# A change to a kernel

A Trainium2 kernel in raw Bass. Each change is traced through the code before it is run; then its result is given, and at the end why.

## The inputs

From the reference program:

~~~python
D_MODEL = 1024
BATCH = 1
SEQ = 256
DEPTH = 4
GRID_W = 64
CTX_LEN = 256
N_MIXERS = 3
N_CONV_LAYERS = (DEPTH + 2) // 3
N_SSM_LAYERS = (DEPTH + 1) // 3
N_ATTN_LAYERS = DEPTH // 3
DEEPNORM_ALPHA = (2 * DEPTH) ** 0.25
DEEPNORM_BETA = (8 * DEPTH) ** -0.25
LN_EPS = 1e-5
RMS_EPS = 1e-6
CONV_WIDTH = 31
SSM_D_INNER = 2 * D_MODEL
SSM_HEAD_DIM = 64
SSM_HEADS = SSM_D_INNER // SSM_HEAD_DIM
SSM_GROUPS = 8
SSM_HPG = SSM_HEADS // SSM_GROUPS
SSM_STATE = 128
SSM_CONV_WIDTH = 5
SSM_CHUNK = 128
SSM_BC = SSM_GROUPS * SSM_STATE
SSM_XBC = SSM_D_INNER + 2 * SSM_BC
SSM_IN = SSM_D_INNER + SSM_XBC + 2 * SSM_HEADS
ATTN_HEAD_DIM = 64
ATTN_HEADS = D_MODEL // ATTN_HEAD_DIM
ATTN_KV_HEADS = 4
ATTN_Q_PER_KV = ATTN_HEADS // ATTN_KV_HEADS
ATTN_QKV = (ATTN_HEADS + 2 * ATTN_KV_HEADS) * ATTN_HEAD_DIM
ATTN_BLOCK = 128
ROPE_THETA = 10000.0
FFN_HIDDEN = -(-8 * D_MODEL // (3 * 256)) * 256
F32 = jnp.float32
kernel_name = "hybrid_conv_ssd_gqa_diffusion_trunk"
~~~

The reference program's inputs, by name, type and shape:

~~~text
x: float32 [1, 256, 1024]
c: float32 [1, 1024]
ctx: float32 [1, 256, 1024]
c_ctx: float32 [1024]
ada_w: float32 [4, 1024, 6144]
ada_b: float32 [4, 6144]
ln_mix_g: float32 [4, 1024]
ln_mix_b: float32 [4, 1024]
ln_ffn_g: float32 [4, 1024]
ln_ffn_b: float32 [4, 1024]
ffn_w1: float32 [4, 1024, 2816]
ffn_w3: float32 [4, 1024, 2816]
ffn_w2: float32 [4, 2816, 1024]
conv_pw1_w: float32 [2, 1024, 2048]
conv_pw1_b: float32 [2, 2048]
conv_dw_w: float32 [2, 31, 1024]
conv_dw_b: float32 [2, 1024]
conv_norm_g: float32 [2, 1024]
conv_norm_b: float32 [2, 1024]
conv_pw2_w: float32 [2, 1024, 1024]
conv_pw2_b: float32 [2, 1024]
ssm_in_w: float32 [1, 1024, 6208]
ssm_conv_w: float32 [1, 5, 4096]
ssm_conv_b: float32 [1, 4096]
ssm_a_log: float32 [1, 64]
ssm_dt_bias: float32 [1, 64]
ssm_d: float32 [1, 32]
ssm_norm_g: float32 [1, 2048]
ssm_out_w: float32 [1, 2048, 1024]
attn_qkv_w: float32 [1, 1024, 1536]
attn_q_norm: float32 [1, 64]
attn_k_norm: float32 [1, 64]
attn_out_w: float32 [1, 1024, 1024]
~~~

## The kernel

This version passes the check below. Parts that the changes do not touch are left out, as marked.

~~~python
from contextlib import ExitStack
import numpy as np
import concourse.bass as bass
from concourse import mybir
F32 = mybir.dt.float32
F32R = mybir.dt.float32r
ALU = mybir.AluOpType
ACT = mybir.ActivationFunctionType
P = 128
D = 1024
KT = D // P
SEG = 256
N = 2 * SEG
DEPTH = 4
MIX, FFN = 0, 1
# ... lines 16 to 19 left out
VW = SEG + 2 * PAD
FH = -(-8 * D // (3 * 256)) * 256
HT = FH // P
# ... lines 23 to 26 left out
HD = 64
CW = 5
XW = SEG + CW - 1
CH = 128
NC = N // CH
PE_TAPS = {0: 6, 3: 11}
CONV_LAYERS, SSM_LAYER, ATTN_LAYER = (0, 3), 1, 2
UNIT = 8 * P
CHUNKS = 6 * D // N
# ... lines 36 to 43 left out
NORMS = [("conv", 0), (MIX, 0), (FFN, 0), (MIX, 1), (FFN, 1), (MIX, 2), (FFN, 2), ("conv", 3), (MIX, 3), (FFN, 3)]
OPERANDS = [((MIX, 0), 8), (("conv", 0), 8), ((FFN, 0), 8), ((MIX, 1), 8), (("ssm", 1), 16), ((FFN, 1), 8), ((MIX, 2), 8),
            (("attn", 2), 8), ((FFN, 2), 8), ((MIX, 3), 8), (("conv", 3), 8), ((FFN, 3), 8)]
X_BASE = {key: sum(n for _, n in OPERANDS[:i]) for i, (key, _) in enumerate(OPERANDS)}
def params():
    at, out = 0, {}
    for name, width in (
# ... lines 51 to 53 left out
        + [("ada_b", DEPTH * 96), ("sconv", 32 * (CW + 1)), ("snorm", 16), ("sskip", 16), ("dt_b", 1), ("a_log", 1),
           ("qk_g", 10), ("eps_ln", 1), ("eps_rms", 1), ("one", 1)]
    ):
        out[name] = (at, width)
        at += width
    return out, at
PAR, NPAR = params()
CST = {"ident": 0, "mask_f": 128, "mask_b": 256, "sel": 384}
NCST = 386
ATT = {"rot": NCST, "headmean": NCST + 128, "cos": NCST + 256, "sin": NCST + 512}
NATT = 768
def program(nc, xT, condT, par_d, cst_d, adaw, wstream, out_d, layers=DEPTH):
    root = ExitStack()
    with root:
# ... lines 68 to 78 left out
        cst = sb("cst_sb", [P, NCST])
# ... lines 80 to 86 left out
        act_tmp = sb("act_tmp", [P, 2, N])
# ... lines 88 to 92 left out
        bank = [root.enter_context(nc.psum_tensor(f"bank{i}", [P, N], F32)) for i in range(8)]
# ... lines 94 to 99 left out
        with ExitStack() as s:
            sb("conv_offset", [P, HT * SEG + 2 * UNIT], F32, s)
# ... lines 102 to 128 left out
        with ExitStack() as s:
            att = sb("att", [P, NATT], F32, s)
            kv = sb("kv", [P, 4, N], F32, s)
            q = sb("q", [P, 8 * SEG], F32, s)
            vtok = sb("vtok", [P, NC, 4 * HD], F32, s)
            qcur = sb("qcur", [P, 2, SEG], F32, s)
# ... lines 135 to 216 left out
        att_landed = sem("att_landed")
        qkv_free = sem("qkv_free")
        qkv_done = sem("qkv_done")
        vt_done = sem("vt_done")
        vt_read = sem("vt_read")
        hsq_ready = sem("hsq_ready")
        hms_done = sem("hms_done")
        hrs_ready = sem("hrs_ready")
        hn_ready = sem("hn_ready")
        rot_done = sem("rot_done")
# ... lines 227 to 235 left out
        STATES = ((6, 0), (6, 1), (7, 0), (3, 0), (3, 1), (7, 1))
        def unit_done(n):
            return 2 + n + 1
        def segs(L):
            return (0, 1) if L < ATTN_LAYER else (1,)
        def first(L):
            return segs(L)[0] * SEG
        def tok(L):
            return slice(first(L), N)
        WIDE = ffn_base(ATTN_LAYER)
        def ring(n):
            return 2 if n < WIDE else 4
        def split_slot(n):
# ... lines 249 to 251 left out
            at = HT * SEG + (u - 2) * UNIT
            return hidh[:, at:at + UNIT], hidl[:, at:at + UNIT]
        def col(name, k, width=1):
            at = PAR[name][0]
            return par[:, at + k:at + k + width]
        def modc(L, m, k, c):
            at = (m * KT + k) * 2 + c
            return mod[:, L % 2, at:at + 1]
# ... lines 260 to 263 left out
        LEAD_IN = {(which, L): 0 if which == FFN and L + 1 == SSM_LAYER else 2 for which in (MIX, FFN) for L in range(DEPTH)}
# ... lines 265 to 267 left out
        def _(sp):
            sp.dma_start(condraw[:, :, :], condT).then_inc(cond_landed, 16)
            for c in range(EARLY):
                sp.dma_start(ada_early[:, c, :, :], adaw[c, :, :, :]).then_inc(early_landed[c], 16)
                if c == 0:
                    sp.dma_start(cst[:, :], cst_d[:, 0:NCST]).then_inc(par_landed, 16)
# ... lines 274 to 282 left out
            with sp.Fori(1, whole // 4) as i:
# ... lines 284 to 287 left out
            for k in range(KT):
                sp.wait_ge(h_ready, k + 1)
                if layers == DEPTH:
                    sp.dma_start(out_d[:, k, :], h[:, k, SEG:N]).then_inc(out_landed, 16)
# ... lines 292 to 295 left out
        def _(pool):
# ... lines 297 to 301 left out
            for a, b in ((0, min(WIDE, used)), (WIDE, used)):
                if b - a >= 8:
                    with pool.Fori(0, (b - a) // 4) as i:
# ... lines 305 to 310 left out
        def _(act):
# ... lines 312 to 318 left out
            def high_part(base, g=0, stride=4):
                hi, _ = split_slot(base)
                n = g * stride + base
                act.wait_ge(raw_landed[base % 4], g * (4 * stride) + 16 * (base // 4 + 1))
                back = 2 if base < WIDE + 2 else 4
                act.wait_ge(split_free, n + (3 - back))
                act.activation(hi, raw[:, base % 4, :], ACT.Copy).then_inc(hi_ready, 1)
            def high_parts(a, b):
                b = min(b, used)
                for a, b in ((a, min(b, WIDE)), (max(a, WIDE), b)):
                    if b - a >= 8:
                        with act.Fori(0, (b - a) // 4) as i:
                            for c in range(4):
                                high_part(a + c, i)
                        a += (b - a) // 4 * 4
                    for n in range(a, b):
                        high_part(n)
            def first_residual():
                for k in range(KT):
                    act.wait_ge(x_ready, k + 1)
                    for c in range(2):
                        t = slice(c * SEG, (c + 1) * SEG)
                        ins = act.activation(h[:, k, t], h[:, k, t], ACT.Identity, scale=ALPHA, bias=gbias[:, k, c:c + 1])
                    ins.then_inc(ah_ready, 1)
            def squares(kind, L, src, tiles):
                li = NORMS.index((kind, L))
                for m in tiles:
# ... lines 346 to 350 left out
                    act.activation(act_tmp[:, m % 2, tok(L)], src(m), ACT.Square).then_inc(sq_ready, 1)
            def inverse_deviation(kind, L):
                act.wait_ge(var_ready, NORMS.index((kind, L)) + 1)
                act.activation(rs[:, tok(L)], tmp[:, 1, tok(L)], ACT.Ln, bias=col("eps_ln", 0))
                act.drain()
                act.activation(rs[:, tok(L)], rs[:, tok(L)], ACT.Exp, scale=-0.5).then_inc(rstd_ready, 1)
            def post_norm(L, which, a, end):
                li = NORMS.index((which, L))
                src = lambda m: h[:, m, tok(L)]
# ... lines 360 to 364 left out
                high_parts(a, early)
                squares(which, L, src, range(4))
                high_parts(early, early + 1)
                squares(which, L, src, range(4, KT))
                inverse_deviation(which, L)
                final = which == FFN and L == layers - 1
# ... lines 371 to 374 left out
                if final:
                    for k in range(KT):
                        act.wait_ge(u_ready, KT * li + k + 1)
                        act.activation(src(k), src(k), ACT.Identity, scale=col(f"ln_ffn_g{L}", k),
                                       bias=col(f"ln_ffn_b{L}", k)).then_inc(h_ready, 1)
                    return
                x0 = X_BASE[(FFN, L) if which == MIX else (MIX, L + 1)]
                for k in range(KT):
                    act.wait_ge(u_ready, KT * li + k + 1)
                    for c in segs(L):
                        t = slice(c * SEG, (c + 1) * SEG)
                        ins = act.activation(act_tmp[:, k % 2, t], h[:, k, t], ACT.Identity,
# ... lines 387 to 391 left out
                    if k == 2:
                        high_parts(early + 1, end + ring(end))
                    if k in (5, 7) and LEAD_IN[which, L]:
                        high_part(end + ring(end) + (k == 7))
                next_residual(KT - 1)
            def conv_mixer(L):
                j = CONV_LAYERS.index(L)
                act.preload_act_table_set("sigmoid_and_others")
                def pair(g, skip=0):
                    for c in range(skip, 3):
                        high_part(mix_base(L) + ring(mix_base(L)) + c, g)
                    for p in range(2):
# ... lines 404 to 408 left out
                        act.activation(act_tmp[:, p, tok(L)], bank[2 * p + 1][:, tok(L)], ACT.Sigmoid,
                                       bias=par[:, bass.ds(g * 2 + (PAR[f"pw1_b{j}"][0] + KT + p), 1)]
                                       ).then_inc(cgate_done[L], 1)
                    high_part(mix_base(L) + ring(mix_base(L)) + 3, g)
                    for p in range(2):
                        act.wait_ge(cpair_free[L], g * 2 + p + 3)
                        for i in range(PE_TAPS[L]):
                            w = par[:, bass.ds(g * (2 * (TAPS + 1)) + (p * (TAPS + 1) + PAR[f"dw{j}"][0] + i), 1)]
# ... lines 417 to 423 left out
                pair(0, LEAD_IN[FFN, L - 1] if L else 0)
                with act.Fori(1, 4) as g:
# ... lines 426 to 432 left out
                for m in range(KT):
                    act.wait_ge(u_ready, KT * li + m + 1)
                    z = cz[:, m * n:(m + 1) * n]
                    act.activation(z, z, ACT.Silu, scale=col(f"cn_g{j}", m), bias=col(f"cn_b{j}", m)
                                   ).then_inc(silu_ready, 1)
                lead = mix_base(L) + 16 + ring(mix_base(L))
                if L == 0:
                    high_parts(lead, lead + 2)
# ... lines 441 to 444 left out
            def ffn(L):
                act.preload_act_table_set("silu_and_others")
                lead = ring(ffn_base(L))
                if L + 1 < layers:
                    c0 = CHUNKS * (L + 1)
                def group(g, skip=0):
                    for c in range(skip, 2):
                        high_part(ffn_base(L) + lead + c, g)
                    if L + 1 < layers:
                        load_ada(g + (c0 + 1), 0, g * 2 + (2 * c0 + 1))
                        load_ada(g + (c0 + 1), 1, g * 2 + (2 * c0 + 2))
                    high_part(ffn_base(L) + lead + 2, g)
                    for p in range(2):
                        if p == 0:
                            act.wait_ge(pair_done[L], g + 1)
                        else:
                            act.wait_ge(split_free, unit_done(ffn_base(L) + g * 4 + 3))
                        act.wait_ge(pair_free[L], g * 2 + p + 1)
                        act.activation(act_tmp[:, p, tok(L)], bank[2 * p][:, tok(L)], ACT.Silu
                                       ).then_inc(gate_done[L], 1)
                    high_part(ffn_base(L) + lead + 3, g)
                group(0, LEAD_IN[MIX, L])
                with act.Fori(1, FG) as g:
                    group(g)
                post_norm(L, FFN, ffn_base(L) + 4 * FG + lead, ffn_base(L) + FFN_UNITS)
            def ssm_project(q, role):
# ... lines 471 to 474 left out
                else:
                    r = role - 2
                    act.activation(xraw[:, r, :, 2:2 + SEG], half(bank[r % 2][:, :]), ACT.Copy).then_inc(proj_read, 1)
# ... lines 478 to 480 left out
            def ssm_group(it, gg):
                g = it * 2 + gg
                last = isinstance(it, int) and gg == 1
                base = mix_base(SSM_LAYER) + 7 + 6 * gg
                def decay(n):
# ... lines 486 to 489 left out
                    act.activation(act_tmp[:, n % 2, :], bank[(2, 4, 5)[n % 3]][:, :], ACT.Exp).then_inc(e_ready, 1)
                def unit(role):
# ... lines 492 to 495 left out
                    high_part(base + r, it, 12)
# ... lines 497 to 517 left out
            def ssm_mixer():
                b = mix_base(SSM_LAYER)
                t = lambda i: yall[0:64, i * N:(i + 1) * N]
                high_part(b + 2)
# ... lines 522 to 524 left out
                act.activation(t(3), t(2), ACT.Ln, bias=col("one", 0)[0:64, :]).then_inc(dt_log, 1)
                act.activation(t(9)[:, 0:1], col("a_log", 0)[0:64, :], ACT.Exp).then_inc(a_ready, 1)
                def project(q):
                    ssm_project(q, q + 1)
                    high_part(b + q + 2)
# ... lines 530 to 532 left out
                for c in range(NC):
                    cols = slice(c * CH, (c + 1) * CH)
                    for rows, end in ((slice(0, 32), (c + 1) * CH - 1), (slice(32, 64), c * CH)):
                        ins = act.activation(t(7)[rows, cols], cum[rows, cols], ACT.Exp, scale=-1.0,
# ... lines 537 to 546 left out
                act.activation(tokq[:, 3, :, :], bank[3][:, 256:512].rearrange("p (c h) -> p c h", c=NC), ACT.Exp
                               ).then_inc(tot_ready, 1)
                with act.Fori(0, GROUPS // 2 - 1) as it:
                    ssm_group(it, 0)
                    ssm_group(it, 1)
                ssm_group(GROUPS // 2 - 1, 0)
                ssm_group(GROUPS // 2 - 1, 1)
                act.preload_act_table_set("natural_log_exp_and_others")
                act.wait_ge(yg_ready, 2 * GROUPS)
                def squares_of(g):
                    if g >= 2:
                        act.wait_ge(gsq_used, g - 1)
                    for e in range(2):
                        act.activation(gsq[:, g % 2, e, :], yall[:, (2 * g + e) * N:(2 * g + e + 1) * N], ACT.Square
                                       ).then_inc(gsq_ready, 1)
                squares_of(0)
                for g in range(GROUPS):
                    if g + 1 < GROUPS:
                        squares_of(g + 1)
                    act.wait_ge(gsq_used, g + 1)
                    if g >= 2:
                        act.wait_ge(grs_used, g - 1)
                    act.activation(grs[:, g % 2, :], bank[4 + g % 2][:, :], ACT.Ln, scale=4.0, bias=col("eps_rms", 0))
                    act.drain()
                    act.activation(grs[:, g % 2, :], grs[:, g % 2, :], ACT.Exp, scale=-0.5).then_inc(grs_ready, 1)
                    if g:
                        high_part(b + 50 + g)
                post_norm(SSM_LAYER, MIX, b + 58, b + 65)
            def attn_mixer():
# ... lines 576 to 608 stand in the diff
                                   bias=asm_[:, s % 4, 1:2], accum_out=asm_[:, s % 4, 2:3]).then_inc(ex_ready, 1)
                def steps(it, last):
                    for s in range(8):
                        if not (last and s == 7):
                            numerators(it * 8 + s + 1, s + 1)
                        act.wait_ge(ptr_done, it * 8 + s + 1)
                        act.activation(pT[:, s % 2, :], bank[4 + s % 2][:, :], ACT.Copy).then_inc(pt_ready, 1)
                numerators(0, 0)
                with act.Fori(0, 3) as it:
                    steps(it, False)
                steps(3, True)
                post_norm(ATTN_LAYER, MIX, b + 14, WIDE)
            act.wait_ge(cond_landed, 16)
            act.wait_ge(cleared, 1)
            act.activation(cond[:, :, 0:2], condraw[:, :, :], ACT.Silu).then_inc(cond_ready, 1)
            act.wait_ge(par_landed, 32)
            load_ada(EARLY, 0, 2 * EARLY)
            load_ada(EARLY, 1, None)
            high_parts(0, 2)
            for L in range(layers):
                if L in CONV_LAYERS:
                    conv_mixer(L)
                elif L == SSM_LAYER:
                    ssm_mixer()
                else:
                    attn_mixer()
                ffn(L)
        @block.tensor
        def _(pe):
            def four_tiles(n, like, xk, banks, cols, start, last=False, tile_done=(), before=None,
# ... lines 639 to 643 left out
                for t, kk in order:
# ... lines 645 to 648 left out
                    w = slice((kk * 4 + t) * P, (kk * 4 + t + 1) * P)
                    hi, lo = xk[kk]
                    for i, (a, b) in enumerate(((whi, hi), (wlo, hi), (whi, lo))):
                        mm = pe.matmul(banks[t][:, cols], a[:, w], b, start=start and kk == 0 and i == 0,
# ... lines 653 to 657 left out
            def x_tiles(cols, ku):
                return [(xh[:, 2 * ku + kk, cols], xl[:, 2 * ku + kk, cols]) for kk in range(2)]
# ... lines 660 to 688 left out
            def conv_shift(L, src):
                for m in range(4):
                    pe.wait_ge(z_ready, 4 * CONV_LAYERS.index(L) + m + 1)
                    mm = pe.matmul(bank[0][:, tok(L)], meanm[:, 1, :], src(m), start=m == 0, stop=m == 3)
                mm.then_inc(shift_done, 1)
            def conv_moments(L, src):
                li = NORMS.index(("conv", L))
                for m in range(KT):
                    pe.wait_ge(d_ready, KT * li + m + 1)
                    mm = pe.matmul(bank[1][:, tok(L)], meanm[:, 0, :], src(m), start=m == 0, stop=m == KT - 1)
# ... lines 699 to 701 left out
                    pe.matmul(bank[2][:, tok(L)], meanm[:, 0, :], act_tmp[:, m % 2, tok(L)], start=m == 0,
# ... lines 703 to 714 left out
            def ada_columns(c, b=5, at=0):
                pe.wait_ge(ada_row, c + 1)
                for q in range(4):
                    mm = pe.matmul(bank[b][:, bass.ds(at + 2 * q, 2)], adarow[:, q * P:(q + 1) * P],
                                   cst[:, CST["sel"]:CST["sel"] + 2], start=True, stop=True)
                mm.then_inc(ada_col, 1)
            def conv_mixer(L):
# ... lines 722 to 730 left out
                def taps(g):
                    for p in range(2):
                        pe.wait_ge(diag_ready[L], g * 2 + p + 1)
                        for i in range(PE_TAPS[L]):
                            mm = pe.matmul(half(bank[4 + p][:, :])[:, segs(L)[0]:2, :], diag[:, p, i, :],
                                           vbuf[:, p, segs(L)[0]:2, i:i + SEG], start=i == 0, stop=i == PE_TAPS[L] - 1)
# ... lines 737 to 747 left out
                with pe.Fori(0, 3) as g:
# ... lines 749 to 759 left out
            def ffn(L):
# ... lines 761 to 765 left out
                with pe.Fori(0, FG) as g:
                    for ku in range(4):
                        four_tiles(g * 4 + (ffn_base(L) + ku), ffn_base(L) + ku, x_tiles(tok(L), ku), bank[0:4], tok(L),
                                   ku == 0, ku == 3, [None, pair_done[L], None], before if ku == 0 else None,
                                   X_BASE[FFN, L] + 2 * ku)
# ... lines 771 to 776 left out
                def hid(k):
                    at = bass.ds(k * (N - first(L)), N - first(L))
                    return hidh[:, at], hidl[:, at]
                pe.wait_ge(pair_free[L], 2 + HT)
                for s in range(2):
# ... lines 782 to 789 left out
                    if s == 1:
                        shift(L, FFN)
                    with pe.Fori(0, (FG - 3) // 4) as i:
# ... lines 793 to 796 left out
                    if s == 1:
                        moments(L, FFN, False)
                    pe.wait_ge(hid_ready[L], HT)
                    unit(FG - 1, FG - 1, False, True)
                moments(L, FFN, True)
            def one_tile(q, slot, to, first=False):
                n = q + mix_base(SSM_LAYER)
                pe.wait_ge(split_ready, n + 1)
                for k in range(KT):
                    w = slice(k * P, (k + 1) * P)
                    if first:
                        pe.wait_ge(x_ready, X_BASE[MIX, SSM_LAYER] + k + 1)
                    for i, (a, b) in enumerate(((wh, xh), (wl, xh), (wh, xl))):
                        mm = pe.matmul(to[:, :], a[:, slot, w], b[:, k, :], start=k == 0 and i == 0,
                                       stop=k == KT - 1 and i == 2)
                mm.then_inc(split_free, 1)
            ORDER = ((0, 1, 2, 3), (1, 0, 3, 2))
            def ssm_group(it, gg):
                g = it * 2 + gg
                last = isinstance(it, int) and gg == 1
                B, C, x0 = xc[:, gg, 0, :], xc[:, gg, 1, :], xc[:, gg, 2:4, :]
                ch = lambda c: slice(c * CH, (c + 1) * CH)
# ... lines 819 to 832 left out
                def head(n):
# ... lines 834 to 839 left out
                    f = slice(r * HD, (r + 1) * HD)
                    for c in range(NC):
                        mm = pe.matmul(y[:, ch(c)], xdt[:, d, c, f], seg[:, n % 3, ch(c)], start=d == 0 and c == 0,
                                       stop=d == 1 and c == ORDER[1][0], skip_group_check=True)
                        at = ORDER[d].index(c)
                        if at:
                            mm = pe.matmul(y[:, ch(c)], hst[:, d, at - 1, f], act_tmp[:, n % 2, ch(c)], start=False,
# ... lines 847 to 852 left out
                for c in range(NC):
                    for t in range(2):
                        at = (c % 2) * 2 * P + t * P
                        mm = pe.transpose(bank[4 + c // 2][:, at:at + P], x0[:, t, ch(c)], ident)
# ... lines 857 to 862 left out
                for d in range(2):
# ... lines 864 to 866 left out
                    for i in range(3):
                        to, at = STATES[3 * d + i]
                        mm = pe.matmul(bank[to][:, at * 256:at * 256 + 256], btok[:, ORDER[d][i], :],
# ... lines 870 to 892 left out
            def ssm_mixer():
# ... lines 894 to 901 left out
                for q, src in enumerate((cum[0:64, :], t(0), t(7))):
                    for c in range(NC):
                        at = (q % 2) * 256 + c * 64
                        pe.transpose(bank[2 + q // 2][:, at:at + 64], src[:, c * CH:(c + 1) * CH], cst[0:64, 0:64])
# ... lines 906 to 908 left out
                with pe.Fori(0, GROUPS // 2 - 1) as it:
                    ssm_group(it, 0)
                    ssm_group(it, 1)
                ssm_group(GROUPS // 2 - 1, 0)
                ssm_group(GROUPS // 2 - 1, 1)
                n0 = mix_base(SSM_LAYER) + 49
                def x16(k):
                    a, b = (xh, xl) if k < KT else (x2h, x2l)
                    return a[:, k % KT, :], b[:, k % KT, :]
                def group_square(g):
                    pe.wait_ge(gsq_ready, 2 * g + 2)
                    if g >= 2:
                        pe.wait_ge(grs_ready, g - 1)
                    for e in range(2):
                        mm = pe.matmul(bank[4 + g % 2][:, :], meanm[:, 0, :], gsq[:, g % 2, e, :], start=e == 0, stop=e == 1)
                    mm.then_inc(gsq_used, 1)
                group_square(0)
                for s in range(2):
                    for ku in range(8):
                        if s == 0 and ku + 1 < GROUPS:
                            group_square(ku + 1)
                        if s == 1 and ku == 7:
                            moments(SSM_LAYER, MIX, False)
                        pe.wait_ge(x_ready, X_BASE["ssm", SSM_LAYER] + 2 * ku + 2)
                        n = n0 + 8 * s + ku
                        four_tiles(n, n, [x16(2 * ku), x16(2 * ku + 1)], bank[4 * s:4 * s + 4], tok(SSM_LAYER), ku == 0,
                                   ku == 7, [y_done] * 3)
                        if s == 1 and ku == 0:
                            shift(SSM_LAYER, MIX)
                moments(SSM_LAYER, MIX, True)
# ... lines 939 to 973 stand in the diff
                    rows = slice(64 * e, 64 * e + 64)
                    if s % 4 == 0:
                        pe.wait_ge(q_ready, it * 2 + a + 1)
                    pe.matmul(bank[s % 4][:, :], qcur[rows, a, qt * CH:(qt + 1) * CH], kv[rows, 2 + a, :],
                              start=True, stop=True).then_inc(sc_done, 1)
                def steps(it, last):
                    for s in range(9):
                        t = it * 8 + s
                        if s < 8 and not (last and s >= 5):
                            if s:
                                pe.wait_ge(ex_ready, t)
                            scores(it + (s + 3) // 8, (s + 3) % 8)
                        if s < 8:
                            pe.wait_ge(pr_ready, t + 1)
                            for c in range(NC):
                                mm = pe.transpose(bank[4 + s % 2][:, c * CH:(c + 1) * CH],
                                                  prob[:, s % 4, c * CH:(c + 1) * CH], cst[:, 0:P])
                            mm.then_inc(ptr_done, 1)
                        if s:
                            a, e, qt = (s - 1) // 4, (s - 1) // 2 % 2, (s - 1) % 2
                            v = slice((2 * a + e) * HD, (2 * a + e + 1) * HD)
                            if (s - 1) % 4 == 0:
                                pe.wait_ge(x_ready, it * 2 + (X_BASE["attn", L] + a - 1))
                            pe.wait_ge(pt_ready, t)
                            for c in range(NC):
                                mm = pe.matmul(bank[6 + a][64 * e:64 * e + 64, qt * CH:(qt + 1) * CH], vtok[:, c, v],
                                               pT[:, (s - 1) % 2, c * CH:(c + 1) * CH], start=c == 0, stop=c == NC - 1)
                            mm.then_inc(pv_done, 1)
                for s in range(3):
                    scores(0, s)
                with pe.Fori(0, 3) as it:
# ... lines 1005 to 1021 left out
        def _(dve):
# ... lines 1023 to 1025 left out
            def ada_to_mod(c, chunk, L):
                dve.wait_ge(ada_col, c + 1)
                dve.tensor_tensor(mod[:, L % 2, bass.ds(chunk * 8, 8)], bank[5][:, 0:8],
                                  par[:, bass.ds(chunk * 8 + (PAR["ada_b"][0] + 96 * L), 8)], ALU.add
                                  ).then_inc(mod_ready, 1)
            def finish_mod(L, scales=(1, 4)):
# ... lines 1032 to 1035 left out
                if L in CONV_LAYERS and 4 in scales:
                    gate = mod[:, L % 2, 32:48].rearrange("p (k c) -> p k c", c=2)
                    b = col(f"pw2_b{CONV_LAYERS.index(L)}", 0, KT)
# ... lines 1039 to 1041 left out
            def first_operand(k):
                for c in range(2):
                    t = slice(c * SEG, (c + 1) * SEG)
# ... lines 1045 to 1050 left out
            def fold_affine(L, which):
                nl, m = (L, 3) if which == MIX else (L + 1, 0)
                g, b = (col(f"ln_{lname(which)}_{x}{L}", 0, KT) for x in "gb")
# ... lines 1054 to 1062 left out
                if which == FFN and nl in CONV_LAYERS:
                    dve.tensor_tensor(affine[:, 40:48], affine[:, 40:48], gbias[:, :, 1], ALU.add)
            def deviations(kind, L, src):
# ... lines 1066 to 1077 left out
                for m in range(2):
                    centre(src(m), L)
# ... lines 1080 to 1082 left out
            def normalise(kind, L, m, src):
# ... lines 1084 to 1086 left out
                dve.tensor_tensor(src(m), src(m), rs[:, tok(L)], ALU.mult).then_inc(u_ready, 1)
            def post_norm(L, which, n_sweep):
                li = NORMS.index((which, L))
                src = lambda m: h[:, m, tok(L)]
                final = which == FFN and L == layers - 1
                dve.wait_ge(ah_ready, KT * (2 * L + which) + KT)
                def residual_sum(m, done=None):
# ... lines 1094 to 1098 left out
                    for c in segs(L):
                        u = slice(c * SEG, (c + 1) * SEG)
# ... lines 1101 to 1105 left out
                square = lambda m: act_tmp[:, m % 2, tok(L)]
# ... lines 1107 to 1115 left out
                dve.tensor_tensor(p(0), src(0), src(1), ALU.add)
                dve.tensor_tensor(p(1), src(2), src(3), ALU.add)
# ... lines 1118 to 1122 left out
                for m in range(4):
                    dve.tensor_tensor(src(m), src(m), bank[0][:, tok(L)], ALU.subtract).then_inc(d_ready, 1)
                dve.scalar_tensor_tensor(p(1), bank[0][:, tok(L)], -4.0, p(0), ALU.mult, ALU.add).then_inc(dsum_ready, 1)
                square_sum(0)
                for m in range(4, KT):
                    dve.tensor_tensor(src(m), src(m), bank[0][:, tok(L)], ALU.subtract)
# ... lines 1129 to 1133 left out
                dve.tensor_tensor(p(0), src(4), src(5), ALU.add).then_inc(dsum_ready, 1)
# ... lines 1135 to 1138 left out
                dve.tensor_tensor(p(1), src(6), src(7), ALU.add).then_inc(dsum_ready, 1)
                square_sum(3)
                deviations(which, L, src)
                if not final:
                    nxt = L + (which == FFN)
# ... lines 1144 to 1147 left out
                    elif nxt == ATTN_LAYER:
                        dve.memset(credit[:, 2:3], 0.0).then_inc(qkv_free, 4)
                def low(k):
                    dve.wait_ge(xf_ready, xf_before + k + 1)
                    dve.tensor_tensor(xl[:, k, tok(L)], act_tmp[:, k % 2, tok(L)], xh[:, k, tok(L)].bitcast(F32),
                                      ALU.subtract).then_inc(x_ready, 1)
                xf_before = KT * (2 * L + which)
                for k in range(KT):
                    normalise(which, L, k, src)
                    if not final:
                        dve.drain()
                        for c in segs(L):
                            t = slice(c * SEG, (c + 1) * SEG)
                            dve.tensor_scalar(xh[:, k, t], h[:, k, t], affine[:, 2 * k + c:2 * k + c + 1],
                                              affine[:, 16 + 2 * k + c:17 + 2 * k + c], ALU.mult, ALU.add)
                    if k + 2 < KT:
                        centre(src(k + 2), L)
# ... lines 1165 to 1167 left out
            def conv_mixer(L):
# ... lines 1169 to 1172 left out
                dve.memset(vbuf[:, :, :, PAD + SEG:VW], 0.0)
# ... lines 1174 to 1176 left out
                def pair(g, last, counted):
                    for p in range(2):
# ... lines 1179 to 1181 left out
                        dve.scalar_tensor_tensor(
                            vbuf[:, p, lo:2, PAD:PAD + SEG], half(bank[2 * p][:, :])[:, lo:2, :],
                            par[:, bass.ds(m + PAR[f"pw1_b{j}"][0], 1)], half(act_tmp[:, p, :])[:, lo:2, :],
                            ALU.add, ALU.mult).then_inc(cpair_free[L], 1)
                        dve.tensor_copy(dwc[:, p, :],
                                        par[:, bass.ds(m * (TAPS + 1) + PAR[f"dw{j}"][0], TAPS + 1)])
                    dve.drain()
                    for tap in range(PE_TAPS[L], TAPS):
                        for p in range(2):
                            acc = half(cacc[:, p, :])[:, lo:2, :]
                            v = vbuf[:, p, lo:2, tap:tap + SEG]
# ... lines 1193 to 1207 left out
                    for p in range(2):
                        m = g * 2 + p
                        dve.wait_ge(taps_done[L], m + 3)
                        ins = dve.tensor_tensor(cz[:, bass.ds(m * n, n)], cacc[:, p, tok(L)], bank[4 + p][:, tok(L)],
# ... lines 1212 to 1216 left out
                with dve.Fori(0, 2) as g:
# ... lines 1218 to 1221 left out
                if L == 0:
                    dve.wait_ge(ada_col, CHUNKS)
                    dve.tensor_tensor(mod[:, 0, 8 * EARLY:96], bank[7][:, 0:96 - 8 * EARLY],
                                      col("ada_b", 8 * EARLY, 96 - 8 * EARLY), ALU.add).then_inc(mod_ready, CHUNKS - EARLY)
# ... lines 1226 to 1239 left out
            def ffn(L):
                with dve.Fori(0, FG) as g:
                    if L + 1 < layers:
                        ada_to_sbuf(g + CHUNKS * (L + 1))
                    for p in range(2):
                        m = g * 2 + p
                        at = bass.ds(m * (N - first(L)), N - first(L))
                        s, y = act_tmp[:, p, tok(L)], bank[2 * p + 1][:, tok(L)]
                        dve.wait_ge(gate_done[L], m + 1)
                        dve.tensor_tensor(tmp[:, p, tok(L)], s, y, ALU.mult)
                        dve.tensor_tensor(hidh[:, at], s, y, ALU.mult).then_inc(pair_free[L], 1)
                        dve.drain()
                        dve.tensor_tensor(hidl[:, at], tmp[:, p, tok(L)], hidh[:, at].bitcast(F32), ALU.subtract
# ... lines 1253 to 1259 left out
            def ssm_conv(g, r):
                if r == 0:
                    at = PAR["sconv"][0]
                    for role, first_tile, step in ((0, 16, 1), (1, 24, 1), (2, 0, 2), (3, 1, 2)):
                        src = par[:, bass.ds(g * ((CW + 1) * step) + (at + (CW + 1) * first_tile), CW + 1)]
                        dve.tensor_copy(sconv[:, role, :], src)
                    dve.drain()
                if isinstance(g, int) and g == 0:
# ... lines 1268 to 1274 left out
                for tap in range(CW):
                    v, w = xraw[:, r, :, tap:tap + SEG], sconv[:, r, tap:tap + 1]
# ... lines 1277 to 1282 left out
            ORDER = ((0, 1, 2, 3), (1, 0, 3, 2))
            def ssm_group(it, gg):
                g = it * 2 + gg
                last = isinstance(it, int) and gg == 1
# ... lines 1287 to 1290 left out
                for d in range(2):
                    dve.tensor_copy(tg[:, :, d, :], tokq[:, :, :, :].rearrange("p q c h -> p (q c) h")
                                    [:, :, bass.ds(g * HPG + d * 32, HPG)])
                    ins = dve.tensor_copy(pick[0:64, d * HPG:(d + 1) * HPG, :],
                                          wide(cst[0:64, bass.ds(g * HPG + d * 32, HPG)], P))
# ... lines 1296 to 1306 left out
                def scaled_x(dst, q, d):
                    for b in range(2):
                        f = tg[:, q * NC + 2 * b:q * NC + 2 * b + 2, d, :]
                        ins = dve.tensor_tensor(heads4(dst[:, 2 * b:2 * b + 2, :]),
# ... lines 1311 to 1313 left out
                def states(d):
                    dve.wait_ge(st_done, g * 2 + d + 1)
                    for i in range(3):
                        to, at = STATES[3 * d + i]
                        new = bank[to][:, at * 256:at * 256 + 256]
# ... lines 1319 to 1337 left out
                def exponent(n):
# ... lines 1339 to 1342 left out
                    for c in range(NC):
                        cols = slice(c * CH, (c + 1) * CH)
                        ins = dve.tensor_scalar(seg[:, n % 3, cols], bank[(2, 4, 5)[n % 3]][:, cols],
                                                tg[:, c, d, r:r + 1], 0.0, ALU.subtract, ALU.min)
                    ins.then_inc(seg_ready, 1)
                def weigh(n):
# ... lines 1349 to 1352 left out
                    dve.tensor_tensor(act_tmp[:, n % 2, :], act_tmp[:, n % 2, :], xc[:, gg, 1, :], ALU.mult
# ... lines 1354 to 1364 left out
                for t in range(2):
                    y = yall[:, bass.ds(g * (2 * N) + t * N, N)]
                    dve.scalar_tensor_tensor(y, xc[:, gg, 2 + t, :], par[:, bass.ds(g * 2 + (PAR["sskip"][0] + t), 1)],
                                             bank[6 + t][:, :], ALU.mult, ALU.add)
                dve.drain()
                for t in range(2):
                    y = yall[:, bass.ds(g * (2 * N) + t * N, N)]
                    dve.tensor_tensor(y, y, zs[:, t, :], ALU.mult).then_inc(yg_ready, 1)
            def ssm_mixer():
# ... lines 1374 to 1377 left out
                dve.memset(xraw[:, :, :, 2 + SEG:XW], 0.0)
                dve.memset(ones, 1.0)
                dve.wait_ge(split_free, unit_done(mix_base(SSM_LAYER)))
                dve.tensor_scalar(x, bank[1][0:64, :], col("dt_b", 0)[0:64, :], None, ALU.add).then_inc(dt_read, 1)
# ... lines 1382 to 1405 left out
                for c in range(NC):
                    cols = slice(c * CH, (c + 1) * CH)
                    dve.tensor_tensor_scan(cum[0:32, cols], ones[0:32, 0:CH], nx[0:32, cols], 0.0, ALU.mult, ALU.add)
                    ins = dve.tensor_tensor_scan(cum[32:64, cols][:, ::-1], ones[32:64, 0:CH], nx[32:64, cols][:, ::-1],
# ... lines 1410 to 1412 left out
                for c in range(NC):
                    for rows, end in ((slice(0, 32), (c + 1) * CH - 1), (slice(32, 64), c * CH)):
# ... lines 1415 to 1429 left out
                with dve.Fori(0, GROUPS // 2 - 1) as it:
# ... lines 1431 to 1434 left out
                for g in range(GROUPS):
                    dve.wait_ge(grs_ready, g + 1)
                    f32 = (tmp, act_tmp)[g % 2]
                    for e in range(2):
                        k = 2 * g + e
                        a, b = (xh, xl) if k < KT else (x2h, x2l)
                        args = (yall[:, k * N:(k + 1) * N], col("snorm", k), grs[:, g % 2, :], ALU.mult, ALU.mult)
# ... lines 1442 to 1444 left out
                    for e in range(2):
                        k = 2 * g + e
                        a, b = (xh, xl) if k < KT else (x2h, x2l)
                        dve.tensor_tensor(b[:, k % KT, :], f32[:, e, :], a[:, k % KT, :].bitcast(F32), ALU.subtract
                                          ).then_inc(x_ready, 1)
                    dve.memset(credit[:, 2:3], 0.0).then_inc(grs_used, 1)
            def attn_mixer():
                dve.wait_ge(att_landed, 16)
                dve.wait_ge(vt_done, 1)
                for b in range(2):
                    ins = dve.tensor_copy(vtok[:, 2 * b:2 * b + 2, :], bank[6 + b][:, :].rearrange("p (c f) -> p c f", c=2))
                ins.then_inc(vt_read, 1)
                cos, sin = (att[:, ATT[n] - NCST:ATT[n] - NCST + SEG].unsqueeze(1) for n in ("cos", "sin"))
                def rotary(c0, gain, src, blocks):
                    t = slice(N - blocks * SEG, N)
                    wide = lambda a: a.rearrange("p (b t) -> p b t", b=blocks)
                    c, s_ = (a.broadcast_to([P, blocks, SEG]) for a in (cos, sin))
                    for e in range(2):
                        dve.wait_ge(hrs_ready, c0 + e + 1)
                        x = src(e, 0)
                        dve.scalar_tensor_tensor(x, x, gain, rsh[:, e, :], ALU.mult, ALU.mult).then_inc(hn_ready, 1)
                    dve.drain()
                    for e in range(2):
                        dve.wait_ge(rot_done, c0 + e + 1)
                        dve.tensor_tensor(wide(rtmp[:, e, 0, t]), wide(src(e, t.start)), c, ALU.mult)
                        dve.tensor_tensor(wide(rtmp[:, e, 1, t]), wide(bank[6 + e][:, t]), s_, ALU.mult)
                    dve.drain()
                    for e in range(2):
# ... lines 1473 to 1480 stand in the diff
                def maximum(t, s):
                    m = asm_[:, s % 4, :]
                    dve.wait_ge(sc_done, t + 1)
                    dve.tensor_reduce(m[:, 0:1], bank[s % 4][:, :], mybir.AxisListType.X, ALU.max)
                    dve.drain()
                    dve.tensor_scalar(m[:, 1:2], m[:, 0:1], -0.125, None, ALU.mult).then_inc(mx_ready, 1)
                def probabilities(t, s):
                    m = asm_[:, s % 4, :]
                    dve.wait_ge(ex_ready, t + 1)
                    dve.reciprocal(m[:, 3:4], m[:, 2:3])
                    dve.drain()
                    dve.tensor_scalar(prob[:, s % 4, :], prob[:, s % 4, :], m[:, 3:4], None, ALU.mult
                                      ).then_inc(pr_ready, 1)
                def output(it, a):
                    dve.wait_ge(pv_done, it * 8 + 4 * a + 4)
                    k = bass.ds(it + 4 * a, 1)
                    dve.tensor_copy(tmp[:, a, SEG:N], bank[6 + a][:, 0:SEG])
                    dve.tensor_copy(xh[:, k, SEG:N], bank[6 + a][:, 0:SEG].unsqueeze(1))
                    dve.drain()
                    dve.tensor_tensor(xl[:, k, SEG:N], tmp[:, a:a + 1, SEG:N], xh[:, k, SEG:N].bitcast(F32),
                                      ALU.subtract).then_inc(x_ready, 1)
                def steps(it, last):
                    for s in range(8):
                        if s in (3, 7) and not last:
                            next_q(it + 1, s // 4)
                        if not (last and s >= 6):
                            maximum(it * 8 + s + 2, s + 2)
                        if not (last and s == 7):
# ... lines 1509 to 1517 left out
                with dve.Fori(0, 3) as it:
# ... lines 1519 to 1525 left out
            with dve.Fori(0, EARLY) as c:
# ... lines 1527 to 1533 left out
            for L in range(layers):
# ... lines 1535 to 1546 left out
                post_norm(L, FFN, [n0 + FG - 1, n0 + 2 * FG - 1])
# ... lines 1548 to 1555 left out
def weight_units(i, layers=DEPTH):
    units = []
    def four(t, cols, ks):
        for k in ks:
            units.append([t[c][0][2 * k + kk, m] for kk in range(2) for c, m in enumerate(cols)])
# ... lines 1561 to 1569 left out
    for L in range(layers):
# ... lines 1571 to 1583 left out
        if L == ATTN_LAYER:
            w = np.asarray(i["attn_qkv_w"][0])
            kv = HD * 4
            w = np.concatenate([w[:, D + kv:], w[:, D:D + kv], w[:, :D][:, head_order()]], axis=1)
# ... lines 1588 to 1600 left out
def small_parameters(i):
    out = np.zeros((P, NPAR), np.float32)
    def put(name, a):
        at, width = PAR[name]
        a = np.asarray(a)
        out[:a.shape[0], at:at + width] = a
# ... lines 1607 to 1627 left out
    put("qk_g", np.concatenate([qk[0]] * 2 + [qk[1]] * 8, axis=1))
# ... lines 1629 to 1632 left out
def constants():
    c = np.zeros((P, NCST + NATT), np.float32)
# ... lines 1635 to 1638 left out
    rot = np.zeros((P, P), np.float32)
    rot[r[1::2], r[0::2]] = -1.0
    rot[r[0::2], r[1::2]] = 1.0
    c[:, ATT["rot"]:][:, :P] = rot
    c[:, ATT["headmean"]:][:, :P] = (r[None, :] // HD == r[:, None] // HD) / np.float32(HD)
    inv = np.float32(10000.0) ** (-np.arange(0, 32, 2, dtype=np.float32) / np.float32(32))
    t = np.arange(SEG)
    ang = np.concatenate([(t // 64).astype(np.float32)[:, None] * inv, (t % 64).astype(np.float32)[:, None] * inv], 1)
    c[:, ATT["cos"]:][:, :SEG] = np.cos(ang).T[(r % HD) // 2]
    c[:, ATT["sin"]:][:, :SEG] = np.sin(ang).T[(r % HD) // 2]
# ... lines 1649 to 1662 left out
def kernel(**inputs):
# ... lines 1664 to 1668 left out
    out = nc.dram_tensor("out", (P, KT, SEG), F32, kind="ExternalOutput").ap()
    program(nc, *args, out)
    got = run_bass_kernel_spmd(nc, [arrays], core_ids=[0]).results[0]["out"]
    return np.ascontiguousarray(got.transpose(2, 1, 0).reshape(1, SEG, D))
~~~

## The check

Each version is built for the chip and then run in the instruction-level simulator with its race detector on. The run must end, and the outputs must be finite and agree with the reference within bounds. A version can fail by a data race, a semaphore race, a deadlock, NaN or inf, wrong values, a read of memory that it has not written, or a refusal by the build. The simulator fills memory that was never written with NaN and refuses most reads of bytes that still belong to an earlier tile. The race detector takes semaphore waits and drains, with what follows from them, as order. Queue order serves between TensorE's matmuls and transposes, except in the row-tile case below; on another engine it does not order a compute instruction's write after an earlier compute instruction's read, whatever the distance. It also counts as data races, when nothing orders them, two engines on one PSUM bank and 32-partition quadrant, reads included; two matmuls from different row tiles of one tiling mode into one bank and quadrant; and two Pool instructions in which different Q7 cores both read or both write the same 16 partitions, the cores being counted from each operand's start partition. A wait on an engine's compute instruction covers its earlier compute instructions. Most reads of SBUF or PSUM bytes last written under another tensor's name are refused, padding included.

## Change 1, to the kernel above

~~~diff
--- before.py
+++ after.py
@@ -576,33 +576,43 @@
                 b = mix_base(ATTN_LAYER)
                 act.preload_act_table_set("natural_log_exp_and_others")
                 act.dma_start(att[:, :], cst_d[:, NCST:NCST + NATT]).then_inc(att_landed, 16)
-                def copy_out(g, i, to):
-                    for c in range(LEAD_IN[FFN, ATTN_LAYER - 1] if isinstance(g, int) else 0, 3):
-                        high_part(b + 2 + c, g)
+                def copy_out(g, to):
                     for t in range(4):
                         if t < 3:
                             act.wait_ge(qkv_done, g * 3 + t + 1)
                         else:
                             act.wait_ge(split_free, unit_done(b + g * 4 + 3))
-                        dst, src = to(i, t)
+                        dst, src = to(t)
                         act.activation(dst, src, ACT.Copy).then_inc(qkv_free, 1)
-                    high_part(b + 5, g)
-                copy_out(0, 0, lambda i, t: (kv[:, t, :], bank[t][:, :]))
-                with act.Fori(0, 2) as i:
-                    copy_out(i + 1, i, lambda i, t: (q[:, bass.ds(i * (4 * SEG) + t * SEG, SEG)], bank[t][:, SEG:N]))
-                def head_scales(c0, src):
+                def head_squares(src):
+                    act.drain()
                     for e in range(2):
                         act.activation(act_tmp[:, e, :], src(e), ACT.Square).then_inc(hsq_ready, 1)
+                def head_scales(c0):
+                    if c0:
+                        act.wait_ge(hn_ready, c0)
                     for e in range(2):
                         act.wait_ge(hms_done, c0 + e + 1)
                         act.activation(rsh[:, e, :], bank[4 + e][:, :], ACT.Ln, bias=col("eps_rms", 0))
                     act.drain()
                     for e in range(2):
                         act.activation(rsh[:, e, :], rsh[:, e, :], ACT.Exp, scale=-0.5).then_inc(hrs_ready, 1)
-                    act.wait_ge(hn_ready, c0 + 2)
-                head_scales(0, lambda e: kv[:, 2 + e, :])
-                with act.Fori(0, 2) as i:
-                    head_scales(i * 2 + 2, lambda e: q[:, bass.ds(i * (4 * SEG) + e * N, N)])
+                high_parts(b + 2 + LEAD_IN[FFN, ATTN_LAYER - 1], b + 5)
+                copy_out(0, lambda t: (kv[:, t, :], bank[t][:, :]))
+                high_parts(b + 5, b + 7)
+                head_squares(lambda e: kv[:, 2 + e, :])
+                high_parts(b + 7, b + 8)
+                head_scales(0)
+                for g in (1, 2):
+                    high_parts(b + 4 + 4 * g, b + 5 + 4 * g)
+                    copy_out(g, lambda t: (q[:, (4 * g - 4 + t) * SEG:(4 * g - 3 + t) * SEG], bank[t][:, SEG:N]))
+                    high_parts(b + 5 + 4 * g, b + 6 + 4 * g)
+                    if g == 1:
+                        high_parts(b + 10, b + 11)
+                    head_squares(lambda e: q[:, (2 * g - 2 + e) * N:(2 * g - 1 + e) * N])
+                    if g == 1:
+                        high_parts(b + 11, b + 12)
+                    head_scales(2 * g)
                 def numerators(t, s):
                     act.wait_ge(mx_ready, t + 1)
                     act.activation(prob[:, s % 4, :], bank[s % 4][:, :], ACT.Exp, scale=0.125,
@@ -939,35 +949,41 @@
             def attn_mixer():
                 L = ATTN_LAYER
                 b = mix_base(L)
-                def group(g, cols):
+                def group(g, cols, kus=range(4)):
                     def before(t):
                         pe.wait_ge(qkv_free, g * 4 + t + 1)
-                    for ku in range(4):
+                    for ku in kus:
                         four_tiles(g * 4 + (b + ku), b + ku, x_tiles(cols, ku), bank[0:4], cols, ku == 0, ku == 3,
                                    [qkv_done] * 3, before if ku == 0 else None, X_BASE[MIX, L] + 2 * ku)
+                def head_means(c0):
+                    for e in range(2):
+                        pe.wait_ge(hsq_ready, c0 + e + 1)
+                        pe.matmul(bank[4 + e][:, :], att[:, ATT["headmean"] - NCST:ATT["headmean"] - NCST + P],
+                                  act_tmp[:, e, :], start=True, stop=True).then_inc(hms_done, 1)
+                def rotate(c0, src, cols):
+                    for e in range(2):
+                        pe.wait_ge(hn_ready, c0 + e + 1)
+                        pe.matmul(bank[6 + e][:, cols], att[:, ATT["rot"] - NCST:ATT["rot"] - NCST + P], src(e),
+                                  start=True, stop=True).then_inc(rot_done, 1)
                 group(0, slice(0, N))
-                with pe.Fori(0, 2) as i:
-                    group(i + 1, slice(SEG, N))
-                pe.wait_ge(qkv_free, 16)
+                group(1, slice(SEG, N), (0, 1))
+                pe.wait_ge(qkv_free, 8)
                 for c in range(NC):
                     for t in range(2):
                         at = (c % 2) * 2 * P + t * P
                         mm = pe.transpose(bank[6 + c // 2][:, at:at + P], kv[:, t, c * CH:(c + 1) * CH], cst[:, 0:P])
                 mm.then_inc(vt_done, 1)
+                pe.wait_ge(att_landed, 16)
+                head_means(0)
+                group(1, slice(SEG, N), (2, 3))
                 pe.wait_ge(vt_read, 1)
-                pe.wait_ge(att_landed, 16)
-                def head_products(c0, rotated, cols):
-                    for e in range(2):
-                        pe.wait_ge(hsq_ready, c0 + e + 1)
-                        pe.matmul(bank[4 + e][:, :], att[:, ATT["headmean"] - NCST:ATT["headmean"] - NCST + P], act_tmp[:, e, :],
-                                  start=True, stop=True).then_inc(hms_done, 1)
-                    for e in range(2):
-                        pe.wait_ge(hn_ready, c0 + e + 1)
-                        pe.matmul(bank[6 + e][:, cols], att[:, ATT["rot"] - NCST:ATT["rot"] - NCST + P], rotated(e),
-                                  start=True, stop=True).then_inc(rot_done, 1)
-                head_products(0, lambda e: kv[:, 2 + e, SEG:N], slice(SEG, N))
-                with pe.Fori(0, 2) as i:
-                    head_products(i * 2 + 2, lambda e: q[:, bass.ds(i * (4 * SEG) + e * N, N)], slice(0, N))
+                rotate(0, lambda e: kv[:, 2 + e, SEG:N], slice(SEG, N))
+                group(2, slice(SEG, N), (0, 1))
+                head_means(2)
+                group(2, slice(SEG, N), (2, 3))
+                rotate(2, lambda e: q[:, e * N:(e + 1) * N], slice(0, N))
+                head_means(4)
+                rotate(4, lambda e: q[:, (2 + e) * N:(3 + e) * N], slice(0, N))
                 pe.wait_ge(rope_done, 6)
                 def scores(it, s):
                     a, e, qt = s // 4, s // 2 % 2, s % 2
@@ -1473,8 +1489,8 @@
                         dve.tensor_tensor(src(e, t.start), rtmp[:, e, 0, t], rtmp[:, e, 1, t], ALU.add
                                           ).then_inc(rope_done, 1)
                 rotary(0, col("qk_g", 0), lambda e, at: kv[:, 2 + e, at:N], 1)
-                with dve.Fori(0, 2) as i:
-                    rotary(i * 2 + 2, col("qk_g", 2), lambda e, at: q[:, bass.ds(i * (4 * SEG) + (e * N + at), N - at)], 2)
+                for i in range(2):
+                    rotary(i * 2 + 2, col("qk_g", 2), lambda e, at: q[:, (2 * i + e) * N + at:(2 * i + e + 1) * N], 2)
                 dve.drain()
                 def next_q(it, a):
                     dve.tensor_copy(qcur[:, a, :], q[:, bass.ds(it * SEG + 4 * a * SEG, SEG)]).then_inc(q_ready, 1)
~~~

### Trace

1. The hunks in order.
 - ACT: `copy_out(g, to)` loses its `high_part` calls. `head_squares` (a drain, then `act_tmp[:, e, :]`, `hsq_ready`) is split from `head_scales` (`rsh`, banks 4 and 5, `hms_done`, `hrs_ready`, `hn_ready`). Weight parts b+4 to b+13 become explicit `high_parts`, and the loops over g = 1, 2 are unrolled.
 - PE: `group` takes `kus`; `head_products` splits into `head_means` (banks 4, 5) and `rotate` (banks 6, 7). Groups 1 and 2 are cut in halves around them. `wait_ge(qkv_free, 16)` becomes 8, and `vt_read` moves later.
 - DVE: the two q `rotary` calls become a Python loop with static slices.

2. Is every weight unit still split once and in order? `LEAD_IN[FFN, 1]` is 2, because L+1 = 2 is not `SSM_LAYER`. The old code issued b+4, b+5, then b+6 to b+9, then b+10 to b+13.
 - New prologue: b+4; copies; b+5, b+6; squares; b+7; scales.
 - New g=1: b+8; copies; b+9; b+10; squares; b+11; scales.
 - New g=2: b+12; copies; b+13; squares; scales.
 The order is b+4..b+13 without gap, and `post_norm(ATTN_LAYER, MIX, b + 14, WIDE)` continues. Each range is shorter than 8, so no loop is made inside `high_parts`. Its `raw_landed` value, 16*(n//4+1), equals the old loop form.

3. Can the split ring and PE lock? In this range back = 2, so `high_part(n)` waits `split_free >= n+1`; `unit_done(n-2)` is also n+1. Thus part n needs unit n-2 finished. Walking ACT against PE:
 - b+4 needs unit b+2, in group 0. The copies need `qkv_done` 1..3 and unit b+3. `qkv_free` starts at the DVE's 4 and reaches 8.
 - PE group 1 (0, 1): `before` needs 5..8, met. Unit b+5 needs part b+5, which needs only b+3. Part b+6 needs b+4, just run.
 - PE waits `qkv_free` 8, transposes, then waits `att_landed` and `hsq_ready` 1, 2. ACT reaches the squares after part b+6, so these come.
 - Part b+7 needs b+5, done before the transposes. `head_scales(0)` needs `hms_done` 1, 2, given by `head_means(0)`.
 - PE units b+6, b+7 have their parts. ACT part b+8 needs b+6; `copy_out(1)` needs b+7. Both run before PE's `vt_read` wait.

4. Continuing the same walk for the middle and last trips.
 - `vt_read` follows `vt_done` on DVE, and `rotate(0)` needs `hn_ready` 1, 2, which follow `hrs_ready` 1, 2.
 - PE group 2 (0, 1) needs `qkv_free` 9..12, from `copy_out(1)`. Parts b+8 and b+9 need b+6 and b+7. Part b+10 needs b+8, so ACT gets to `hsq_ready` 3, 4.
 - PE `head_means(2)` runs. Part b+11 needs b+9, done. PE units b+10, b+11 follow.
 - ACT `head_scales(2)` waits `hn_ready` 2 and `hms_done` 3, 4. Then b+12 needs b+10, `copy_out(2)` needs b+11, and b+13 needs b+11.
 - PE `rotate(2)` needs `hn_ready` 3, 4: DVE has `rot_done` 1, 2 from `rotate(0)` and `hrs_ready` 3, 4.
 - `head_means(4)` needs `hsq_ready` 5, 6; `head_scales(4)` waits `hn_ready` 4; `rotate(4)` and `rope_done` 6 follow.
 No cycle appears.

5. Can interleaving spoil the open accumulations? Group 1 leaves banks 0 to 3 partial after ku = 1, while transposes write banks 6, 7 and `head_means` banks 4, 5. The Trainium skill's PSUM page says a starting matmul clears the written bits of its own 2 KiB bank only. Banks 0 to 3 keep their bits, and ku = 2 continues with start False. No engine reads those banks until `qkv_done` for that group. Closed.

6. Are banks 4 and 5 rewritten while ACT reads them? `head_means(2)` waits `hsq_ready` 3, incremented by a square that follows the earlier `Ln` reads and the drains. The same holds for `hsq_ready` 5. In the other direction `Ln` of bank 4+e waits `hms_done` c0+e+1, so ACT on bank 4 and PE on bank 5 are on different banks. Earlier layer users finish on DVE before `x_ready`, which group 0 needs.

7. Banks 6 and 7: `rotate(0)` overwrites the transposed V. `pe.wait_ge(vt_read, 1)` still stands before it. `rotate(2)` overwrites what `rotary(0)` read: it waits `hn_ready` 3, a DVE instruction after those reads and after a drain. `rotate(4)` waits `hn_ready` 5 likewise. DVE reading bank 6 after `rot_done` can overlap PE on bank 7, a different bank.

8. `act_tmp`: does the next square overwrite an operand of a pending head mean? Between squares 1, 2 and squares 3, 4 stands `act.wait_ge(hms_done, c0 + e + 1)` with values 1, 2; then 3, 4. Readers in the previous `post_norm` (`low`) precede `x_ready`, hence `qkv_done`. Ordered.

9. `rsh`: the end wait on `hn_ready` c0+2 became a start wait `if c0: act.wait_ge(hn_ready, c0)`. Before `Ln` for c0 = 2 both readers of trip 0 are done (value 2); for c0 = 4 the value is 4. The dropped last wait, 6, would protect only a later write of `rsh`, and nothing printed afterwards in attention writes it. `Ln` to `Exp` keeps its drain.

10. Same-engine reads on ACT: squares read kv or q just copied by ACT. `head_squares` begins with `act.drain()`, after the copies. DVE's in-place scaling waits `hrs_ready`, later than the squares, so that read is safe too. PE's transposes read kv tiles 0 and 1, while rotary changes tiles 2 and 3.

11. Is 8 enough for `qkv_free`? It equals 4 plus the four kv copies, all that the transposes need. Increment 9 needs `qkv_done` 4, from unit b+7, which PE issues after that wait, so no other increment can meet it. The lost 16 guarded scores writing banks 0 to 3 over `copy_out(2)`. `rope_done` 6 needs `hrs_ready` 5, 6, issued by ACT after those copies and a drain, so the guard survives.

12. Indices: g=1 copies q[0:1024], g=2 q[1024:2048]; squares use q[0:N], [N:2N], then [2N:3N], [3N:4N]; q has 2048 columns. `rotate(2)`, `rotate(4)` and DVE's `(2 * i + e) * N` agree. Lambdas capturing g or i are called within their own trip. `att` is read after `att_landed` on PE and DVE; `rtmp` reuse has DVE drains between. `four_tiles` is partly left out, but receives the same n, `like`, start and last values.

13. The riskiest access is `head_means(2)` writing banks 4 and 5 during the projection; `hsq_ready` 3 behind `head_squares`' drain closes it. The tightest progress condition, part b+10 before squares 3, 4, closes because unit b+8 precedes `head_means(2)`. No fault remains among the printed lines, so the forecast is a pass.

Verdict before the run: it passes the check (chance of passing: 89 in 100).

### Result

The version passed the check.

## Why change 1 passed

A near version failed with a data race:

~~~text
RaceCondition: Single-core race (core 0)
READ(q) without proper synchronization with prior op WRITE(q) which is Activation instruction #851, but this READ is only synchronized with Activation instructions through #847.
Prior Instruction I-1648 : ACT Activation wait:S[qkv_done]>=7 out=[dt.float32@q_set+1024:[[2048, 128], [1, 256]]] in=[dt.float32@bank0_set+256:[[512, 128], [1, 256]], 0, 1, 0] func=ActivationFunctionType.Copy  update:S[qkv_free]++1
Current Instruction I-1658 : ACT Activation out=[dt.float32@act_tmp_set:[[1024, 128], [1, 512]]] in=[dt.float32@q_set+1024:[[2048, 128], [1, 512]], 0, 1, 0] func=ActivationFunctionType.Square  update:S[hsq_ready]++1
~~~

From that version to this one:

~~~diff
--- before.py
+++ after.py
@@ -586,4 +586,5 @@
                         act.activation(dst, src, ACT.Copy).then_inc(qkv_free, 1)
                 def head_squares(src):
+                    act.drain()
                     for e in range(2):
                         act.activation(act_tmp[:, e, :], src(e), ACT.Square).then_inc(hsq_ready, 1)
~~~

The weakest place is ACT reading q straight after ACT copied it. `copy_out(2, ...)` writes q[1024:2048], and `head_squares` for g = 2 reads the same columns. `act.drain()` at the head of `head_squares` orders the reads.

The near version lacked only that line. Its message pairs the copy into `q_set+1024`, waiting `qkv_done` >= 7 (g = 2, t = 0), with the Square of 512 columns from there. The Square was ordered only through #847; the copy is #851.

The earlier two trips were likely covered indirectly. Part b+6 waits for unit b+4, whose `before` waits `qkv_free` 5 to 8, the kv copies included. Part b+10 waits for unit b+8 and thus `qkv_free` 9 to 12. At g = 2 only part b+13 stands between; unit b+11 needs no such copy.

The deciding rule is the checker's, shown by the message and by the repair that passed: issue order on ACT does not order a read after a write, while a drain does. In the kernel before the change, likely `pe.wait_ge(qkv_free, 16)` protected the squares through the `vt_done`, `vt_read` and `hms_done` chain for the q squares; what ordered the first kv square there is not shown by a run.

On a chip. No chip run of this version is shown, and a pass in the simulator leaves that open.

The trace in hindsight. The forecast was right, and step 10 decided it: it named the copy-to-square read and the drain that orders it. Step 10 treats all three trips alike; the near run shows the drain is missed at g = 2. Step 6 rests on left-out lines for the earlier users of banks 4 and 5, and step 12 on the left-out lines of `four_tiles`. The pass settles, for the simulator, the progress walk of steps 3 and 4, the `rsh` and `act_tmp` reuse, and the lowered `qkv_free` wait.

To carry over. When a shared ACT copy and its ACT reader are moved next to each other, check every trip for a drain or a wait that implies the copies finished, the last trip above all, since a later group's wait may cover only the earlier ones.
